# A change to a kernel

A Trainium2 kernel in raw Bass. Each change is traced through the code before it is run; then its result is given, and at the end why.

## The inputs

From the reference program:

~~~python
D_MODEL = 1024
BATCH = 1
SEQ = 256
DEPTH = 2
DEC_BATCH = 1
DEC_SEQ = 1024
PAST_LEN = 256
GRID_W = 64
EPS = 1e-6
ADA_CHUNKS = 6
DN_HEADS = 4
DN_DK = 128
DN_DV = 128
DN_CONV = 3
DN_CHUNK = 64
QK_WIDTH = DN_HEADS * DN_DK
V_WIDTH = DN_HEADS * DN_DV
POOL_WINDOWS = (2, 4, 8, 16)
POOL_GROUPS = 4
POOL_WIDTH = D_MODEL // 2
POOL_GW = POOL_WIDTH // POOL_GROUPS
OFF_Z = 2 * QK_WIDTH + V_WIDTH
OFF_AB = OFF_Z + V_WIDTH
OFF_POOL = OFF_AB + 4 * DN_HEADS
MIX0_IN = OFF_POOL + POOL_WIDTH
HY_WIDTH = D_MODEL
HY_ORDER = 2
HY_SHORT = 3
HY_EMB = 33
HY_BANDS = (HY_EMB - 1) // 2
HY_FFN = 64
HY_MAX_DECAY = math.log(1e-2) / 0.3
HY_MIN_DECAY = math.log(1e-2) / 1.5
FFN_HIDDEN = 2816
FFN_CONV = 3
kernel_name = 'hybrid_deltanet_pool_hyena_diffusion_step'
~~~

The reference program's inputs, by name, type and shape:

~~~text
x_prompt: float32 [1, 256, 1024]
x_sample: float32 [1, 1024, 1024]
state_l0_fwd: float32 [1, 4, 128, 128]
state_l0_bwd: float32 [1, 4, 128, 128]
c: float32 [1, 1024]
c_ctx: float32 [1024]
l0_ada_w: float32 [1024, 6144]
l0_ada_b: float32 [6144]
l0_norm1: float32 [1024]
l0_w_in: float32 [1024, 2576]
l0_dn_conv_w: float32 [3, 1536]
l0_dn_a_log: float32 [2, 4]
l0_dn_dt_bias: float32 [2, 4]
l0_dn_norm_w: float32 [128]
l0_pool_w: float32 [4, 128, 128]
l0_pool_scale: float32 [512]
l0_w_out: float32 [1024, 1024]
l0_norm2: float32 [1024]
l0_ffn_up: float32 [1024, 5632]
l0_ffn_conv_w: float32 [3, 3, 2816]
l0_ffn_conv_b: float32 [2816]
l0_ffn_down: float32 [2816, 1024]
l1_ada_w: float32 [1024, 6144]
l1_ada_b: float32 [6144]
l1_norm1: float32 [1024]
l1_w_in: float32 [1024, 3072]
l1_hy_short_w: float32 [3, 3072]
l1_hy_short_b: float32 [3072]
l1_hy_w1: float32 [33, 64]
l1_hy_b1: float32 [64]
l1_hy_w2: float32 [64, 64]
l1_hy_b2: float32 [64]
l1_hy_w3: float32 [64, 64]
l1_hy_b3: float32 [64]
l1_hy_w4: float32 [64, 4096]
l1_hy_freq: float32 [64]
l1_hy_bias: float32 [2, 1024]
l1_w_out: float32 [1024, 1024]
l1_norm2: float32 [1024]
l1_ffn_up: float32 [1024, 5632]
l1_ffn_conv_w: float32 [3, 3, 2816]
l1_ffn_conv_b: float32 [2816]
l1_ffn_down: float32 [2816, 1024]
final_norm: float32 [1024]
~~~

## The kernel

This version passes the check below. Parts that the changes do not touch are left out, as marked.

~~~python
import math
from contextlib import ExitStack
import concourse.bass as bass
import numpy as np
from concourse import mybir
F32 = mybir.dt.float32
F32R = mybir.dt.float32r
ALU = mybir.AluOpType
ACT = mybir.ActivationFunctionType
AX = mybir.AxisListType
P = 128
D = 1024
KD = D // P
NS, NP_ = 1024, 256
N = NS + NP_
NT = N // P
# ... lines 17 to 23 left out
KH = HIDDEN // P
# ... lines 25 to 47 left out
    sq = np.zeros((P, 8, P))
# ... lines 49 to 61 left out
    inv = np.zeros((4, N))
    for g, w in enumerate(WINDOWS):
        for a, n, _ in GROUPS:
# ... lines 65 to 79 left out
    lo, hi = math.log(1e-2) / 1.5, math.log(1e-2) / 0.3
# ... lines 81 to 115 left out
    def __init__(self, sem, names, rounds=1, before=0):
        self.sem, self.names, self.rounds, self.before = sem, list(names), rounds, before
        self.index = {s: i for i, s in enumerate(self.names)}
        assert len(self.index) == len(self.names)
        self.made = 0
    def at(self, step, round_=0):
        return self.before + round_ * len(self.names) + self.index[step] + 1
    def end(self):
        return self.before + self.rounds * len(self.names)
    def did(self, step, round_=0):
        self.made += 1
        assert self.before + self.made == self.at(step, round_), (self.names, step, round_, self.made)
        return self.sem, 1
def build(nc, A, OUT):
    with ExitStack() as ctx:
        def sem(name):
            return ctx.enter_context(nc.semaphore(name))
        pieces = []
        PS = ctx.enter_context(nc.psum_tensor("PS", [P, 8, 512], F32))
        PSF = PS[:, :, :].rearrange("p b n -> p (b n)")
        class Region:
            def __init__(self, a, b):
                self.a, self.b = a, b
            def take(self, *shape, dtype=F32):
                n = math.prod(shape)
                self.a = -(-self.a // 8) * 8
                assert self.a + n <= self.b, (self.a, n, self.b)
                pieces.append(nc.alloc_sbuf_tensor_at(f"piece{len(pieces)}", [P, n], dtype, offset=BASE + 4 * self.a))
                v = pieces[-1][:, :]
                self.a += n
                if len(shape) == 2:
                    v = v.rearrange("p (a b) -> p a b", b=shape[1])
                if len(shape) == 3:
                    v = v.rearrange("p (a b c) -> p a b c", b=shape[1], c=shape[2])
                return v
# ... lines 151 to 153 left out
        XT_AT, HT_AT, FIX_AT, W_AT = 0, KD * N, 3 * KD * N, 3 * KD * N + 1400
        XT = Region(XT_AT, HT_AT).take(KD, N)
        hr = Region(HT_AT, FIX_AT)
        (HH, HH32), (HL, _) = hr.half(KD, N), hr.half(KD, N)
        fix = Region(FIX_AT, W_AT)
        VC = fix.take(VTILES * P)
        ident = fix.take(P)
        ones = fix.take(P)
        MOD = fix.take(2, 48, 2)
        SCALE_A = fix.take(5, KD, 2)
        eps = fix.take(1)
        CS = fix.take(KD, 2)
        SEL = fix.take(2)
        def vec(name, i=0, n=1):
            return VC[:, VCOL[name] + i:VCOL[name] + i + n]
# ... lines 169 to 174 left out
        used = {}
        def steps(name, names, rounds=1):
            handle, before = used.get(name) or (sem(name), 0)
            s = Steps(handle, names, rounds, before)
            used[name] = handle, s.end()
            return s
        landings = {}
        class Landing:
            def __init__(self, name, count):
                self.sem, self.before = landings.get(name) or (sem(name), 0)
                landings[name] = self.sem, self.before + 16 * count
            def at(self, k):
                return self.sem, self.before + 16 * k
        def ended(eng, *which):
            for s in which:
                eng.wait_ge(s.sem, s.end())
        progs = {"sp": [], "pe": [], "ve": [], "ac": [], "po": []}
        def program(engine):
            def add(f):
                progs[engine].append(f)
                return f
            return add
# ... lines 197 to 227 left out
        def _(pe):
            pe.wait_ge(s_const, 32)
            pe.wait_ge(s_rows, 16 * nvec[0])
            for half in range(2):
                for t in range(3):
                    m = pe.transpose(PS[:, half, t * P:(t + 1) * P], VR[:, 3 * half + t, :], ident)
                m.then_inc(*pe0.did(f"turn{half}"))
        @program("ve")
        def _(ve):
            ve.memset(VR, 0.0).then_inc(*ve0.did("zero_rows"))
            ve.memset(eps, EPS).then_inc(*ve0.did("eps"))
            ve.wait_ge(s_cond, 32)
            ve.tensor_copy(CS.rearrange("p k j -> p j k"), CR).then_inc(*ve0.did("pair"))
            ve.memset(CW, 0.0).then_inc(*ve0.did("blank"))
            ve.wait_ge(s_const, 32)
            ve.tensor_reduce(SEL, ident.rearrange("p (g c) -> p c g", c=P // 4)[:, 0:2, :], AX.X, ALU.add).then_inc(*ve0.did("select"))
            ve.wait_ge(ac0.sem, ac0.at("silu"))
            ve.wait_ge(ve0.sem, ve0.at("blank"))
            ve.tensor_copy(CW[:, :, 0:2], CS).then_inc(*ve00.did("wide"))
        @program("ac")
        def _(ac):
            for half in range(2):
                ac.wait_ge(pe0.sem, pe0.at(f"turn{half}"))
                ac.activation(VC[:, half * 384:(half + 1) * 384], PS[:, half, 0:384], ACT.Copy)\
                    .then_inc(*ac0.did(f"cols{half}"))
            ac.wait_ge(ve0.sem, ve0.at("pair"))
            ac.activation(CS, CS, ACT.Silu).then_inc(*ac0.did("silu"))
# ... lines 255 to 265 left out
                    eng.wait_ge(pe.sem, pe.at("hi", t - slots))
# ... lines 267 to 269 left out
            def turn(eng, t):
                eng.wait_ge(s_x[t % slots], 16 * (t // slots + 1))
                for half, who in ((0, ve), (1, ac)):
                    if t >= len(pairs):
                        eng.wait_ge(who.sem, who.at(("lo", "hi")[half], t - len(pairs)))
                    for k in range(4):
                        kk = 4 * half + k
                        m = eng.transpose(PS[:, bank(t) + half, k * P:(k + 1) * P], XR[t % slots][:, kk * P:(kk + 1) * P], ident)
                    m.then_inc(*pe.did(("lo", "hi")[half], t))
            def low_channels(eng, t):
                eng.wait_ge(pe.sem, pe.at("lo", t))
                eng.tensor_copy(XT[:, 0:4, t * P:(t + 1) * P], PS[:, bank(t), :].rearrange("p (k t) -> p k t", t=P)).then_inc(*ve.did("lo", t))
                eng.wait_ge(ac.sem, ac.at("square", t))
                eng.tensor_reduce(SS[:, t:t + 1], SQX[t % 2], AX.X, ALU.add).then_inc(*ve.did("sum", t))
# ... lines 284 to 286 left out
                    eng.wait_ge(ve.sem, ve.at("sum", t - 2))
                eng.activation(SQX[t % 2], XR[t % slots], ACT.Square).then_inc(*ac.did("square", t))
                eng.wait_ge(pe.sem, pe.at("hi", t))
# ... lines 290 to 305 left out
        def _(sp):
            for n in range(NA):
                for t in ((0, 1, 2), (3, 4, 5), (6, 7), (8, 9))[n]:
                    x_fetch(sp, t)
                src = A["l0_ada_w"].rearrange("(p k) n -> p k n", k=KD)[:, :, n * 512:(n + 1) * 512]
                sp.dma_start(AW[n % RAWS], src).then_inc(s_aw[n % RAWS], 16)
        @program("ac")
        def _(ac):
            for n in range(NT):
                x_high(ac, n)
# ... lines 316 to 345 left out
                    ve.wait_ge(peT0.sem, peT0.at("turn", n - 2))
# ... lines 347 to 359 left out
            ve.tensor_copy(SCALE_A[:, 4], bcast(vec("final_norm", 0, 8), 2)).then_inc(*veM.did("last"))
        prev = [pe0, ve0, ve00, ac0, peA, peT0, veR, veM] + x_steps
        LO_ON_VE = (2, 5, 7)
        W_FREE, HL_END = (W_AT, W_AT + 3 * N), (FIX_AT - 3 * N, FIX_AT)
        def norm(prev, x_ready, squares, which, shift, early, order=range(KD)):
# ... lines 365 to 385 left out
            def _(eng):
                ended(eng, *prev)
                eng.wait_ge(poS.sem, poS.end())
                for t in range(NT):
                    m = eng.matmul(PS[:, 6, t:t + 1], SQ[0][:, t * P:(t + 1) * P], ones[:, 0:1], start=True, stop=True)
                m.then_inc(*pe.did("sum"))
                eng.wait_ge(ve.sem, ve.at("diag"))
                for b, (a, n) in enumerate(CHUNKS):
                    m = eng.matmul(PS[:, 3 + b, 0:n], ones, DIAG[:, a // P:(a + n) // P, :].rearrange("p t c -> p (t c)"), start=True, stop=True)
                m.then_inc(*pe.did("spread"))
# ... lines 396 to 405 left out
                eng.wait_ge(pe.sem, pe.at("sum"))
# ... lines 407 to 418 left out
                eng.wait_ge(ac2.sem, ac2.at("root"))
                eng.reciprocal(SS, SS).then_inc(*ve.did("inv"))
                eng.wait_ge(ve.sem, ve.at("inv"))
# ... lines 422 to 436 left out
            def _(eng):
                for k in range(1, KD):
                    eng.wait_ge(ac.sem, ac.at("sq", k))
                    if k > 1:
                        eng.wait_ge(poS.sem, poS.at(f"add{k - 1}"))
                    eng.tensor_tensor(SQ[0], SQ[0], slot(k), ALU.add).then_inc(*poS.did(f"add{k}"))
                early["po"](eng)
                for k in po_tiles:
                    eng.wait_ge(ac3.sem, ac3.at(f"hi{k}"))
                    eng.tensor_tensor(HL[:, k, :], T[k % 4], HH32[:, k, :], ALU.subtract).then_inc(*po.did(f"lo{k}"))
# ... lines 447 to 465 left out
            def _(eng):
                eng.wait_ge(ve.sem, ve.at("diag"))
                for b, (a, n) in enumerate(CHUNKS):
                    m = eng.matmul(PS[:, 3 + b, 0:n], ones, DIAG[:, a // P:(a + n) // P, :].rearrange("p t c -> p (t c)"), start=True, stop=True)
                m.then_inc(*pe.did("sum"))
# ... lines 471 to 485 left out
                eng.wait_ge(ac2.sem, ac2.at("root"))
                ended(eng, *prev)
                eng.reciprocal(SS, SS).then_inc(*ve.did("inv"))
                eng.wait_ge(ve.sem, ve.at("inv"))
# ... lines 490 to 504 left out
            def _(eng):
                early["po"](eng)
                for k in po_tiles:
                    eng.wait_ge(ac3.sem, ac3.at(f"hi{k}"))
                    eng.tensor_tensor(HL[:, k, :], T[k % 4], HH32[:, k, :], ALU.subtract).then_inc(*po.did(f"lo{k}"))
# ... lines 510 to 520 left out
                        eng.wait_ge(self.po.sem, self.po.at("lo", i - raws))
                        eng.wait_ge(self.ac.sem, self.ac.at("hi", i - raws))
# ... lines 523 to 530 left out
                        eng.wait_ge(self.pe.sem, self.pe.at("used", i - 2))
# ... lines 532 to 535 left out
                    eng.wait_ge(self.ac.sem, self.ac.at("hi", i))
# ... lines 537 to 539 left out
                    eng.wait_ge(self.po.sem, self.po.at("lo", i))
# ... lines 541 to 552 left out
        def mixer_even(before_norm, prev, h_ready, early):
# ... lines 554 to 618 left out
                    eng.wait_ge(peBt.sem, peBt.at("turn", h - 2))
                eng.activation(BR[h % 2], PS[:, 6 + h % 2, 0:256], ACT.Copy).then_inc(*acBr.did("rows", h))
            def modulation(eng):
                eng.wait_ge(peBt.sem, peBt.end())
                for layer, lo, hi, at in ((0, 4 * NA, 48, 0), (1, 0, 4, (48 - 4 * NA) // 4)):
                    for odd in range(2):
                        n = (hi - lo) // 4
                        out = MOD[:, layer, lo:hi].rearrange("p (a b c) j -> p a b c j", b=2, c=2)[:, :, odd]
                        bias = vec(f"l{layer}_ada_b", lo, hi - lo).rearrange("p (a b c) -> p a b c", b=2, c=2)[:, :, odd].unsqueeze(3).to_broadcast([P, n, 2, 2])
# ... lines 628 to 630 left out
                for i in range(1, 2):
                    layer, second = divmod(i, 2)
# ... lines 633 to 635 left out
                for i in range(1, 2):
                    layer, second = divmod(i, 2)
# ... lines 638 to 726 left out
                            eng.wait_ge(acN.sem, acN.at("sq", n))
# ... lines 728 to 768 left out
            def _(eng):
                ended(eng, *prev)
                eng.wait_ge(veZ.sem, veZ.end())
                for i, (kind, g, _) in enumerate(tiles):
# ... lines 773 to 776 left out
                    if 0 <= i - 7 < N_L2:
                        eng.wait_ge(peN.sem, peN.at("s", i - 7))
                        RB, before = RBS[i - 7], i - 8 if i == 14 else i - 9
# ... lines 780 to 790 left out
                    eng.wait_ge(pe.sem, pe.at("used", i))
# ... lines 792 to 823 left out
            def _(eng):
                ended(eng, *prev)
                for i in range(n_t):
                    if i >= 2:
                        ring.lo(eng, i)
            @program("ve")
            def _(eng):
# ... lines 831 to 833 left out
                for g, w in enumerate(WINDOWS):
                    eng.wait_ge(ac.sem, ac.at("p", g))
                    src = UPAD
                    for i in range(doubled[g]):
# ... lines 838 to 841 left out
                        dst, sh = (PA, PB)[i % 2], 1 << i
# ... lines 843 to 858 left out
                for i in range(12):
# ... lines 860 to 866 left out
                        eng.wait_ge(veN.sem, veN.at("inv", i - 3))
# ... lines 868 to 871 left out
                    for k in range(3):
                        wcol = vec("l0_dn_conv_w", 12 * k + pos[kind] + g)
                        src, dst = PAD[:, k:k + PADN - 2], CV[:, 1:PADN - 1]
# ... lines 875 to 903 left out
                eng.tensor_tensor(HL[:, 4 + g, :], PO[:, g, :], HH32[:, 4 + g, :], ALU.subtract).then_inc(*poP.did("lo", g))
# ... lines 905 to 935 left out
            def chunk(it, d):
                first, count = (0, NS // P) if it < NS // P else (NS // P, NP_ // P)
# ... lines 938 to 1041 left out
            def _(eng):
                ended(eng, *part1, *part2)
                eng.wait_ge(s_small, 64)
                for stage, d, it in SCHEDULE:
                    pe, ve, ac, po, bf, cc, c = pe_d[d], ve_d[d], ac_d[d], po_d[d], B[d], C[d], chunk(it, d)
                    v = int(stage[1:]) if stage[1:].isdigit() else 0
                    def tt(step, out, a, b, op):
# ... lines 1049 to 1190 left out
            def _(eng):
                ended(eng, *part3)
                eng.dma_start(ZT[:, :, NS:N], z_dram[:, :, NS:N].rearrange("h p n -> p h n")).then_inc(s_zb, 16)
                load_out(eng, 1)
                eng.dma_start(XT[:, HEADS:KD], spill[:, HEADS:KD]).then_inc(s_spill, 16)
                eng.wait_ge(poH.sem, poH.end())
                eng.dma_start(XT[:, 0:HEADS], spill[:, 0:HEADS]).then_inc(s_zb, 16)
                for i in range(2, KD):
                    load_out(eng, i)
            @program("pe")
            def _(eng):
                ended(eng, *part3)
                def out_step(i, k, first, last):
                    eng.wait_ge(*((poH.sem, poH.at("lo", k)) if k < HEADS else (poP.sem, poP.at("lo", k - 4))))
# ... lines 1205 to 1209 left out
                    eng.wait_ge(acH.sem, acH.at("sq", i))
# ... lines 1211 to 1221 left out
                first, last = HEADS, HEADS - 1
# ... lines 1223 to 1265 left out
            def _(eng):
# ... lines 1267 to 1269 left out
                    eng.wait_ge(acH.sem, acH.at("sq", i))
# ... lines 1271 to 1273 left out
                eng.wait_ge(veH.sem, veH.at("inv"))
# ... lines 1275 to 1278 left out
                def scale(i):
# ... lines 1280 to 1293 left out
                    eng.wait_ge(ring_out.pe.sem, ring_out.pe.at("used", i))
# ... lines 1295 to 1301 left out
            def _(eng):
                ended(eng, *part3)
                ring_out.lo(eng, 1)
                for i in range(HEADS):
                    eng.wait_ge(acHi.sem, acHi.at("hi", i))
                    eng.tensor_tensor(HL[:, i, :], OT[:, i, :], HH32[:, i, :], ALU.subtract).then_inc(*poH.did("lo", i))
                for i in range(2, KD):
                    ring_out.lo(eng, i)
            part4 = [peH, peHb, acH, acHr, acHi, veH, poH]
            def x_ready(eng, k):
                eng.wait_ge(veP.sem, veP.at("p", OUT_ORDER.index(k)))
            return x_ready, OUT_ORDER, part4 + [ring_out.pe, ring_out.ac, ring_out.po, veP]
        def project(weight, w_free, prev, layer, x_back):
            ring = weight_ring(Region(W_AT + 8 * N, ARENA), KD)
# ... lines 1316 to 1318 left out
            def _(eng):
                ended(eng, *w_free)
                for i in range(KD):
                    ring.load(eng, i, wv[:, :, i * P:(i + 1) * P], (KD, P))
            @program("pe")
            def _(eng):
                ended(eng, *prev)
                for i in range(KD):
                    ring.ready(eng, i)
                    if i >= 2:
                        eng.wait_ge(ve.sem, ve.at("p", i - 2))
                    wh, wl = ring.get(i, (KD, P))
                    for k in range(KD):
                        m = product(eng, 3 * (i % 2), (wh[:, k, :], wl[:, k, :]), (HH[:, k], HL[:, k]), k == 0, k == KD - 1)
                    m.then_inc(*ring.pe.did("used", i))
            @program("ac")
            def _(eng):
                ended(eng, *w_free)
                for i in range(KD):
                    ring.hi(eng, i)
            @program("po")
            def _(eng):
                for i in range(KD):
                    ring.lo(eng, i)
            @program("ve")
            def _(eng):
                ended(eng, *prev)
                eng.wait_ge(*x_back)
                for i in range(KD):
                    eng.wait_ge(ring.pe.sem, ring.pe.at("used", i))
                    for a, n, j in GROUPS:
                        at = 1536 * (i % 2) + a
                        eng.scalar_tensor_tensor(XT[:, i, a:a + n], PSF[:, at:at + n], MOD[:, layer, 16 + i, j:j + 1],
                                                 XT[:, i, a:a + n], ALU.mult, ALU.add).then_inc(*ve.did("sp"[j], i))
            def x_ready(eng, k):
                eng.wait_ge(ve.sem, ve.at("p", k))
# ... lines 1355 to 1361 stand in the diff
            CV = [r.take(N) for _ in range(2)]
            GRID = (ROWS + 2) * (GRID_W + 2)
            PAD = r.take(GRID + NP_ + 2)
            items = []
            for j in range(KH):
                items += [("a", j, 0), ("g", j, 0)]
                for g, tiles in enumerate(GROUPS_OF):
                    if j == min(tiles[-1] + (1 if len(tiles) == 3 else 2), KH - 1):
                        items += [("d", g, m) for m in range(4)]
            at = {it: i for i, it in enumerate(items)}
            ring = weight_ring(r, len(items), 1)
            early.update(ac=lambda eng: [ring.hi(eng, i, size(i)) for i in range(2)], po=lambda eng: [ring.lo(eng, i, size(i)) for i in range(2)])
            pe = ring.pe
            NQ, Q_CHUNK = (2 * KH, 4) if layer == 0 else (0, 0)
            if NQ:
                QW, QR = r.take(KD, P), [r.take(P) for _ in range(2)]
                assert r.a <= ARENA - 256
                peQ, peQt = steps("pe_ada", ["rows"], NQ), steps("pe_ada_turn", ["turn"], NQ)
# ... lines 1380 to 1384 left out
            ac = steps("ac_ffn", ["grid", "line", "gelu", "hi"], KH)
            veZ = steps("ve_zeroffn", ["pad"])
            ve = steps("ve_ffn", taps + ["hid"], KH)
            veD = steps("ve_resffn", ["s0", "p0", "s1", "p1"], 4 * len(GROUPS_OF))
            po = steps("po_ffn", ["lo"], KH)
            peD = steps("pe_down", ["half"], 4 * len(GROUPS_OF))
            upv = A[f"l{layer}_ffn_up"].rearrange("(k p) n -> p k n", p=P)
            down = A[f"l{layer}_ffn_down"]
            w_name, b_name = f"l{layer}_ffn_conv_w", f"l{layer}_ffn_conv_b"
            def shape(item):
                return (len(GROUPS_OF[item[1]]), 2 * P) if item[0] == "d" else (KD, P)
# ... lines 1396 to 1398 left out
            def _(eng):
                ended(eng, *before_norm)
                for i, (kind, j, m) in enumerate(items):
# ... lines 1402 to 1408 left out
                    if i and items[i - 1][0] in "ag" and NQ:
# ... lines 1410 to 1413 left out
                        eng.dma_start(QW, A["l1_ada_w"].rearrange("(p k) n -> p k n", k=KD)[:, :, at:at + P]).then_inc(s_aw[2], 16)
            def turn(eng, q):
                eng.wait_ge(acQ.sem, acQ.at("rows", q))
                at_ = P + 2 * (q // 2)
                eng.matmul(PS[:, 6 + q % 2, at_:at_ + 2], QR[q % 2], SEL, start=True, stop=True).then_inc(*peQt.did("turn", q))
            @program("pe")
            def _(eng):
                for i, (kind, j, mp) in enumerate(items):
# ... lines 1422 to 1431 left out
                    if kind in "ag":
                        for k in range(KD):
# ... lines 1434 to 1436 left out
                            if k == KD - 1:
                                m.then_inc(*pe.did("used", i))
# ... lines 1439 to 1449 left out
                    if mp == 0 and j == len(GROUPS_OF) - 1 and NQ:
                        turn(eng, NQ - 1)
                    if mp == 0:
                        eng.wait_ge(po.sem, po.at("lo", tiles[-1]))
                    before = [q for q in range(i) if items[q][0] in "ag"][-1]
                    rnd = 4 * j + mp
                    for half in range(2):
                        if items[i - 1][0] != "d":
                            eng.wait_ge(*((ac.sem, ac.at("line", items[before][1])) if half == 0 else (ve.sem, ve.at("hid", items[before][1]))))
                        else:
                            eng.wait_ge(veD.sem, veD.at(f"p{half}", rnd - 1))
                        for n, tl in enumerate(tiles):
                            (hh, _), (hl, _) = HIDS[tl % SLOTS]
                            cs = slice(half * P, (half + 1) * P)
# ... lines 1464 to 1466 left out
                    m.then_inc(*pe.did("used", i))
            @program("ac")
            def _(eng):
                ended(eng, *prev)
                eng.wait_ge(veZ.sem, veZ.end())
                for i, (kind, j, m) in enumerate(items):
                    if kind in "ag" and NQ:
                        q = quarter(kind, j)
                        eng.wait_ge(peQ.sem, peQ.at("rows", q))
                        if q >= 2:
                            eng.wait_ge(peQt.sem, peQt.at("turn", q - 2))
                        eng.activation(QR[q % 2], PS[:, 6 + q % 2, 0:P], ACT.Copy).then_inc(*acQ.did("rows", q))
                    if kind == "a":
                        eng.wait_ge(pe.sem, pe.at("used", i))
# ... lines 1481 to 1483 left out
                        eng.activation(inner, psum(0, NS).rearrange("p (r c) -> p r c", c=GRID_W), ACT.Copy).then_inc(*ac.did("grid", j))
                        eng.activation(PAD[:, GRID + 1:GRID + 1 + NP_], PSF[:, NS:N], ACT.Copy).then_inc(*ac.did("line", j))
                        ring.hi(eng, i + 2, size(i + 2))
                        eng.wait_ge(ve.sem, ve.at("line2", j))
                        eng.activation(CV[j % 2], CV[j % 2], ACT.Gelu_apprx_tanh).then_inc(*ac.did("gelu", j))
                    elif kind == "g":
                        ring.hi(eng, i + 2, size(i + 2))
# ... lines 1491 to 1501 stand in the diff
                        (_, hh), (hl, _) = HIDS[j % SLOTS]
                        eng.tensor_tensor(hl, CV[j % 2], hh, ALU.subtract).then_inc(*po.did("lo", j))
            @program("ve")
            def _(eng):
                ended(eng, *prev)
                eng.memset(PAD, 0.0).then_inc(*veZ.did("pad"))
                for i, (kind, j, mp) in enumerate(items):
                    if kind == "d" and j == len(GROUPS_OF) - 1 and mp == 0 and NQ:
                        eng.wait_ge(peQt.sem, peQt.end())
                        for odd in range(2):
                            out = MOD[:, 1, Q_CHUNK:48].rearrange("p (a b) j -> p a b j", b=2)[:, :, odd]
                            bias = vec("l1_ada_b", Q_CHUNK, NQ).rearrange("p (a b) -> p a b", b=2)[:, :, odd]
                            two = PS[:, 6 + odd, P:P + NQ].rearrange("p (a j) -> p a j", j=2)
                            eng.tensor_tensor(out, two, bcast(bias, 2), ALU.add).then_inc(*veQ.did(f"mod{odd}"))
# ... lines 1516 to 1520 left out
                        for i_ in (2, 3):
                            eng.tensor_tensor(SCALE_A[:, i_], SCALE_A[:, i_], bcast(vec(f"l1_norm{i_ - 1}", 0, 8), 2), ALU.mult).then_inc(*veQ.did(f"scale{i_}"))
                    if kind == "a":
# ... lines 1524 to 1526 left out
                            eng.wait_ge(po.sem, po.at("lo", j - 2))
                        eng.wait_ge(ac.sem, ac.at("line", j))
                        for k in range(9):
                            w = vec(w_name, k * KH + j)
                            src = grid[:, k // 3:k // 3 + ROWS, k % 3:k % 3 + GRID_W]
                            if k == 0:
                                eng.tensor_scalar(acc, src, w, vec(b_name, j), ALU.mult, ALU.add).then_inc(*ve.did("grid0", j))
# ... lines 1534 to 1536 left out
                        for k in range(3):
                            w = vec(w_name, (3 + k) * KH + j)
                            src, dst = PAD[:, GRID + k:GRID + k + NP_], CV[j % 2][:, NS:N]
                            if k == 0:
                                eng.tensor_scalar(dst, src, w, vec(b_name, j), ALU.mult, ALU.add).then_inc(*ve.did("line0", j))
                            else:
                                eng.wait_ge(ve.sem, ve.at(f"line{k - 1}", j))
                                eng.scalar_tensor_tensor(dst, src, w, dst, ALU.mult, ALU.add).then_inc(*ve.did(f"line{k}", j))
                    elif kind == "g":
                        eng.wait_ge(ac.sem, ac.at("gelu", j))
                        eng.wait_ge(pe.sem, pe.at("used", i))
                        eng.tensor_tensor(CV[j % 2], CV[j % 2], psum(3, N), ALU.mult).then_inc(*ve.did("hid", j))
                    else:
                        rnd = 4 * j + mp
                        for half in range(2):
                            eng.wait_ge(*((pe.sem, pe.at("used", i)) if half else (peD.sem, peD.at("half", rnd))))
                            mm = 2 * mp + half
                            for a, n, c in GROUPS:
                                at_ = 1536 * half + a
                                eng.scalar_tensor_tensor(XT[:, mm, a:a + n], PSF[:, at_:at_ + n], MOD[:, layer, 40 + mm, c:c + 1],
                                                         XT[:, mm, a:a + n], ALU.mult, ALU.add).then_inc(*veD.did("sp"[c] + str(half), rnd))
# ... lines 1558 to 1567 stand in the diff
        JOBS = [(c, order) for c in range(NCH) for order in range(2)]
        MAGIC = 1.5 * 2.0 ** 23
        TWO_PI_HI = 6.28125
        TWO_PI_LO = 2 * math.pi - TWO_PI_HI
        def row(ap, a, n):
            return ap[:, a:a + n, :].rearrange("p a c -> p (a c)")
        def pair(ap, a, b, n=1):
# ... lines 1575 to 1606 left out
        def unfold(eng, run, K, a, b, m, th, out, dst):
# ... lines 1608 to 1639 left out
        def mixer_hyena(before_norm, prev, h_ready, early):
# ... lines 1641 to 1652 left out
            PADN = N + 4
            ring_from = r.a
            ring_at, r.a = Region(r.a, r.a + 5 * 1024), r.a + 5 * 1024
            PAD, CV = r.take(PADN), [r.take(PADN) for _ in range(2)]
# ... lines 1657 to 1663 left out
            filt_dram = {"s": nc.dram_tensor("filters_s", (len(JOBS), P, 17, HC), F32, kind="Internal").ap(),
                         "p": nc.dram_tensor("filters_p", (len(JOBS), P, 5, HC), F32, kind="Internal").ap()}
# ... lines 1666 to 1680 left out
            for g in "sp":
                T = T_OF[g]
# ... lines 1683 to 1707 left out
            def wait_bank(eng, st, step, rnd):
                q = place[(id(st), step, rnd)]
                if q >= 2:
                    who, what, when = small[q - 2]
# ... lines 1712 to 1721 left out
            def _(eng):
# ... lines 1723 to 1737 left out
                for n in range(n_t + 1):
# ... lines 1739 to 1743 left out
                    if n in LEAF_AT:
                        f = LEAF_AT[n]
                        for q, (g, l) in enumerate(ALL_LEAVES):
                            if q == BEFORE_TURN:
                                store_tokens(n - 1)
                            buf, stored, _ = leaf_slot(f, g, l)
# ... lines 1750 to 1760 left out
                                eng.wait_ge(veF[g].sem, veF[g].at("bias", 2 * c - 1))
# ... lines 1762 to 1770 left out
            def _(eng):
# ... lines 1772 to 1782 left out
                def tap(f, g, b):
                    c, order = JOBS[f]
# ... lines 1785 to 1809 left out
                def turn(n):
                    eng.wait_ge(veW.sem, veW.at("c2", n))
                    for tt in range(NT):
                        at = 1 + tt * P + (2 if tt >= NS // P else 0)
                        m = eng.transpose(PS[:, 3 * (n % 2) + tt // 4, (tt % 4) * P:(tt % 4 + 1) * P], CV[n % 2][:, at:at + P], ident)
                    m.then_inc(*peT.did("t", n))
# ... lines 1816 to 1851 left out
            def _(eng):
# ... lines 1853 to 1860 left out
                def leaf(f, g, l):
# ... lines 1862 to 1865 left out
                    buf, stored, count = leaf_slot(f, g, l)
# ... lines 1867 to 1897 left out
                        eng.wait_ge(ring.pe.sem, ring.pe.at("used", n))
# ... lines 1899 to 1910 left out
            def _(eng):
                ended(eng, *prev)
                for n in range(2, n_t):
                    ring.lo(eng, n)
            @program("ve")
            def _(eng):
# ... lines 1917 to 1931 left out
                    eng.scalar_tensor_tensor(ARG[half], TMP[half], -TWO_PI_HI, ARG[half], ALU.mult, ALU.add).then_inc(*ve.did("hi", i))
                    eng.wait_ge(ve.sem, ve.at("hi", i))
                    if i >= 2:
                        eng.wait_ge(acM.sem, acM.at("sin", i - 2))
                    eng.scalar_tensor_tensor(red[half], TMP[half], -TWO_PI_LO, ARG[half], ALU.mult, ALU.add).then_inc(*ve.did("lo", i))
                    eng.wait_ge(ve.sem, ve.at("lo", i))
                    eng.tensor_scalar(red[half], red[half], 3.1415925, -3.1415925, ALU.min, ALU.max).then_inc(*ve.did("clamp", i))
                def taps(g, f):
                    ve, K, T, tn = veF[g], KB[g], TB[g], T_OF[g]
                    order = JOBS[f][1]
# ... lines 1942 to 1948 left out
                            eng.tensor_tensor(K[0:1, 0, :], K[0:1, 0, :], BIAS[0:1, order, :], ALU.add).then_inc(*ve.did("bias", f))
                            eng.wait_ge(ve.sem, ve.at("bias", f))
# ... lines 1951 to 1954 left out
                for n in range(n_t + 1):
# ... lines 1956 to 1962 left out
                    if n < n_t:
# ... lines 1964 to 1967 left out
                        for k in range(3):
                            wcol = vec("l1_hy_short_w", 24 * k + col)
                            src, dst = PAD[:, k:k + PADN - 2], CV[n % 2][:, 1:PADN - 1]
# ... lines 1971 to 2028 left out
            def wait_conv_bank(eng, g, k, kind, l):
# ... lines 2030 to 2034 left out
                elif k:
                    before = max(l_ for l_ in LEAVES[g] if bank_of(g, "i", l_) == bank_of(g, kind, l))
# ... lines 2037 to 2049 left out
                eng.wait_ge(ring.pe.sem, ring.pe.at("used", n_t - 2))
# ... lines 2051 to 2070 left out
            def start_tree(eng, k):
                c, order = QUEUE[k]
# ... lines 2073 to 2115 left out
            def _(eng):
# ... lines 2117 to 2121 left out
                def turn(k):
                    c = QUEUE[k][0]
                    for g in "ps":
                        eng.wait_ge(veU[g].sem, veU[g].at("gate", k))
                    for half in range(2):
                        if k == turns[-1]:
                            eng.wait_ge(veO.sem, veO.at(f"lo{half}", c - 1))
                        for tt in range(NT):
                            m = eng.transpose(PS[:, 3 * half + tt // 4, (tt % 4) * P:(tt % 4 + 1) * P], XB[k][:, tt, half * P:(half + 1) * P], ident)
                        m.then_inc(*peO.did(f"t{half}", c))
# ... lines 2132 to 2176 left out
            def _(eng):
                for rnd in range(nj):
                    for g in "ps":
                        K, T = KB2[rnd % 2][g], TB2[rnd % 2][g]
                        for a in LEAVES[g][::2]:
                            kr, ki, tr, ti = quarters(K, T, a)
                            eng.wait_ge(veC[g].sem, veC[g].at(taken(g, a + 1), rnd))
                            eng.tensor_tensor(kr, kr, ti, ALU.subtract).then_inc(*smC[g].did(f"re{a}", rnd))
                            eng.tensor_tensor(ki, ki, tr, ALU.add).then_inc(*smC[g].did(f"im{a}", rnd))
            @program("ve")
            def _(eng):
# ... lines 2188 to 2207 left out
                def gate(g, k, last, scale):
                    order = QUEUE[k][1]
                    dst = XB[k] if order else Z[k % 2]
# ... lines 2211 to 2213 left out
                    eng.scalar_tensor_tensor(row(dst, f, n), row(TB2[k % 2][g], 0, n), scale, row(XB[k], f, n), ALU.mult, ALU.mult).then_inc(*veU[g].did("gate", k))
                for k in range(nj):
# ... lines 2216 to 2222 left out
                    K, T, TP_ = KB2[k % 2]["s"], TB2[k % 2]["s"], TB2[k % 2]["p"]
# ... lines 2224 to 2231 left out
            done = [peO, acO, veO, veT] + [x[g] for x in (peZ, peI, acC, veC, smC, veU) for g in "sp"]
            x_ready, part3 = project(A["l1_w_out"], done, done, 1, (s_x, 32))
            return x_ready, done + part3
        before, early = prev, {}
        prev, h_ready = first_norm(prev, mod(0, 0), early)
        x_ready, order, prev = mixer_even(before, prev, h_ready, early)
        x_ready, prev = ffn_layer(0, x_ready, prev, order)
# ... lines 2239 to 2327 stand in the diff
        def _(eng):
            for f in progs["sp"]:
                f(eng)
        @block.tensor
        def _(eng):
            for f in progs["pe"]:
                f(eng)
        @block.vector
        def _(eng):
            for f in progs["ve"]:
                f(eng)
        @block.scalar
        def _(eng):
            for f in progs["ac"]:
                f(eng)
        @block.gpsimd
        def _(eng):
            for f in progs["po"]:
                f(eng)
_OUTS = {"y_prompt": (1, NP_, D), "y_sample": (1, NS, D), "new_f": (1, HEADS, P, P), "new_b": (1, HEADS, P, P)}
def kernel(**inputs):
# ... lines 2349 to 2351 left out
    arrays, A, OUT = {}, {}, {}
    for name, a in {**inputs, **constants()}.items():
        a = np.ascontiguousarray(a)
        arrays[f"in_{name}"] = a
        A[name] = nc.dram_tensor(f"in_{name}", a.shape, mybir.dt.from_np(a.dtype), kind="ExternalInput").ap()
    for name, shape in _OUTS.items():
        OUT[name] = nc.dram_tensor(f"out_{name}", shape, F32, kind="ExternalOutput").ap()
    build(nc, A, OUT)
    r = run_bass_kernel_spmd(nc, [arrays], core_ids=[0])
    return tuple(r.results[0][f"out_{name}"] for name in _OUTS)
~~~

## The check

Each version is built for the chip and then run in the instruction-level simulator with its race detector on. The run must end, and the outputs must be finite and agree with the reference within bounds. A version can fail by a data race, a semaphore race, a deadlock, NaN or inf, wrong values, a read of memory that it has not written, or a refusal by the build. The simulator fills memory that was never written with NaN and refuses most reads of bytes that still belong to an earlier tile.

## Change 1, to the kernel above

~~~diff
--- before.py
+++ after.py
@@ -1355,7 +1355,7 @@
             return x_ready, [ring.pe, ring.ac, ring.po, ve]
         GROUPS_OF = [list(range(3 * g, 3 * g + 3)) for g in range(6)] + [[18, 19], [20, 21]]
         SLOTS = 4
-        def conv_glu(layer, before_norm, prev, h_ready, early):
+        def conv_glu(layer, before_norm, prev, h_ready, early, tail=None):
             r = Region(W_AT, ARENA)
             HIDS = [(r.half(N), r.half(N)) for _ in range(SLOTS)]
             ring_at = r
@@ -1491,11 +1491,20 @@
                         eng.wait_ge(ve.sem, ve.at("hid", j))
                         eng.activation(HIDS[j % SLOTS][0][0], CV[j % 2], ACT.Copy).then_inc(*ac.did("hi", j))
                     else:
+                        if tail and j == len(GROUPS_OF) - 1 and m:
+                            if m == 1:
+                                eng.wait_ge(pe.sem, pe.at("used", at[("g", KH - 1, 0)]))
+                            for k in (2 * m - 2, 2 * m - 1):
+                                x_ready(eng, k)
+                                tail.square_and_gain(eng, k)
                         ring.hi(eng, i + 2, size(i + 2))
             @program("po")
             def _(eng):
                 ended(eng, *prev)
                 for i, (kind, j, m) in enumerate(items):
+                    if tail and kind == "d" and j == len(GROUPS_OF) - 1 and m:
+                        for k in (2 * m - 2, 2 * m - 1):
+                            tail.add(eng, k)
                     ring.lo(eng, i + 2, size(i + 2))
                     if kind == "g":
                         eng.wait_ge(ac.sem, ac.at("hi", j))
@@ -1558,10 +1567,10 @@
             def x_ready(eng, k):
                 eng.wait_ge(veD.sem, veD.at(f"p{k % 2}", 4 * (len(GROUPS_OF) - 1) + k // 2))
             return x_ready, [peD, ring.pe, ring.ac, ring.po, ac, veZ, ve, veD, po] + ([peQ, peQt, acQ, veQ] if NQ else [])
-        def ffn_layer(layer, x_ready, prev, order=range(KD)):
+        def ffn_layer(layer, x_ready, prev, order=range(KD), tail=None):
             before, early = prev, {}
             prev, h_ready = norm(prev, x_ready, W_FREE, 2 * layer + 1, mod(layer, 3), early, order)
-            return conv_glu(layer, before, prev, h_ready, early)
+            return conv_glu(layer, before, prev, h_ready, early, tail)
         T_OF = {"s": NS // P, "p": NP_ // P}
         FIRST = {"s": 0, "p": NS // P}
         LEAVES = {"s": range(8), "p": range(2)}
@@ -2239,89 +2248,105 @@
         before, early = prev, {}
         prev, h_ready = norm(prev, x_ready, HL_END, 2, mod(1, 0), early)
         x_ready, prev = mixer_hyena(before, prev, h_ready, early)
-        x_ready, prev = ffn_layer(1, x_ready, prev)
+        class FinalRows:
+            def __init__(self):
+                h = Region(HT_AT, FIX_AT)
+                self.SQ = [h.take(N) for _ in range(KD)]
+                self.ac = steps("ac_final_norm", ["sq", "gain"], KD)
+                self.po = steps("po_final_norm", [f"add{k}" for k in range(1, KD - 1)])
+            def square_and_gain(self, eng, k):
+                eng.activation(self.SQ[k], XT[:, k, :], ACT.Square).then_inc(*self.ac.did("sq", k))
+                eng.wait_ge(self.ac.sem, self.ac.at("sq", k))
+                eng.activation(XT[:, k, :], XT[:, k, :], ACT.Identity, bias=0.0, scale=vec("final_norm", k)).then_inc(*self.ac.did("gain", k))
+            def add(self, eng, k):
+                if k:
+                    eng.wait_ge(self.ac.sem, self.ac.at("sq", k))
+                    if k > 1:
+                        eng.wait_ge(self.po.sem, self.po.at(f"add{k - 1}"))
+                    eng.tensor_tensor(self.SQ[0], self.SQ[0], self.SQ[k], ALU.add).then_inc(*self.po.did(f"add{k}"))
+        final_rows = FinalRows()
+        x_ready, prev = ffn_layer(1, x_ready, prev, tail=final_rows)
         def store(prev, x_ready):
             r = Region(W_AT, ARENA)
-            OR = [r.take(D) for _ in range(4)]
-            GAIN, RS = r.take(D), r.take(NT)
-            h = Region(HT_AT, FIX_AT)
-            SQ = h.take(KD, N)
+            OR = [r.take(D) for _ in range(NT)]
+            RS = r.take(NT)
+            SQ, acn, poS = final_rows.SQ, final_rows.ac, final_rows.po
             pairs, SUMS = (0, 2, 4), 6
             EARLY = len(pairs)
+            PARTS = [(0, 4), (4, NT)]
             pe = steps("pe_out", ["lo", "hi"], NT)
             ve = steps("ve_out", ["lo"], NT)
             ac = steps("ac_out", ["hi"], NT)
-            po = steps("po_out", ["gain"], NT)
-            acn, acr = steps("ac_final_norm", ["sq"], KD), steps("ac_final_root", ["root"])
-            poS = steps("po_final_norm", [f"add{k}" for k in range(1, KD)])
-            pen, ven = steps("pe_final_norm", ["sum"]), steps("ve_final_norm", ["inv"])
-            s_gain = sem("gain_landed")
-            s_o = [sem(f"stored{i}") for i in range(len(OR))]
-            def wait_room(eng, t):
-                if t >= len(OR):
-                    eng.wait_ge(s_o[t % len(OR)], 16 * (t // len(OR)))
+            acr = steps("ac_final_root", [f"root{b}" for b in range(len(PARTS))])
+            pen = steps("pe_final_norm", [f"sum{b}" for b in range(len(PARTS))])
+            ven = steps("ve_final_norm", ["add"] + [f"inv{b}" for b in range(len(PARTS))])
+            s_o = sem("stored")
+            def sums(eng, b):
+                for tt in range(*PARTS[b]):
+                    m = eng.matmul(PS[:, SUMS, tt:tt + 1], SQ[0][:, tt * P:(tt + 1) * P], ones[:, 0:1], start=True, stop=True)
+                m.then_inc(*pen.did(f"sum{b}"))
+            def turn(eng, t, half):
+                for k in range(4):
+                    m = eng.transpose(PS[:, pairs[t % EARLY] + half, k * P:(k + 1) * P], XT[:, 4 * half + k, t * P:(t + 1) * P], ident)
+                m.then_inc(*pe.did(("lo", "hi")[half], t))
             @program("pe")
             def _(eng):
                 ended(eng, *prev)
+                eng.wait_ge(acn.sem, acn.at("gain", 3))
+                turn(eng, 0, 0)
+                eng.wait_ge(ven.sem, ven.at("add"))
+                sums(eng, 0)
+                eng.wait_ge(acn.sem, acn.end())
+                turn(eng, 0, 1)
+                for t in range(1, EARLY):
+                    for half in range(2):
+                        turn(eng, t, half)
+                sums(eng, 1)
+                for t in range(EARLY, NT):
+                    for half, who in ((0, ve), (1, ac)):
+                        eng.wait_ge(who.sem, who.at(("lo", "hi")[half], t - EARLY))
+                        turn(eng, t, half)
+            @program("ve")
+            def _(eng):
+                eng.wait_ge(acn.sem, acn.at("sq", KD - 1))
+                eng.wait_ge(poS.sem, poS.end())
+                eng.tensor_tensor(SQ[0], SQ[0], SQ[KD - 1], ALU.add).then_inc(*ven.did("add"))
                 for t in range(NT):
-                    if t == EARLY:
-                        eng.wait_ge(poS.sem, poS.end())
-                        for tt in range(NT):
-                            m = eng.matmul(PS[:, SUMS, tt:tt + 1], SQ[:, 0, tt * P:(tt + 1) * P], ones[:, 0:1], start=True, stop=True)
-                        m.then_inc(*pen.did("sum"))
-                    for half, who in ((0, ve), (1, ac)):
-                        if t >= EARLY:
-                            eng.wait_ge(who.sem, who.at(("lo", "hi")[half], t - EARLY))
-                        for k in range(4):
-                            m = eng.transpose(PS[:, pairs[t % EARLY] + half, k * P:(k + 1) * P], XT[:, 4 * half + k, t * P:(t + 1) * P], ident)
-                        m.then_inc(*pe.did(("lo", "hi")[half], t))
-            @program("ve")
-            def _(eng):
-                eng.wait_ge(acr.sem, acr.end())
-                eng.reciprocal(RS, RS).then_inc(*ven.did("inv"))
-                eng.wait_ge(ven.sem, ven.end())
-                eng.wait_ge(s_gain, 16)
+                    for b, (first, _) in enumerate(PARTS):
+                        if t == (0, 1)[b]:
+                            eng.wait_ge(acr.sem, acr.at(f"root{b}"))
+                            part = RS[:, slice(*PARTS[b])]
+                            eng.reciprocal(part, part).then_inc(*ven.did(f"inv{b}"))
+                        if t == first:
+                            eng.wait_ge(ven.sem, ven.at(f"inv{b}"))
+                    eng.wait_ge(pe.sem, pe.at("lo", t))
+                    eng.tensor_scalar(OR[t][:, 0:512], PS[:, pairs[t % EARLY], :], RS[:, t:t + 1], None, ALU.mult).then_inc(*ve.did("lo", t))
+            @program("ac")
+            def _(eng):
+                for k in (KD - 2, KD - 1):
+                    x_ready(eng, k)
+                    final_rows.square_and_gain(eng, k)
                 for t in range(NT):
-                    eng.wait_ge(pe.sem, pe.at("lo", t))
-                    wait_room(eng, t)
-                    eng.scalar_tensor_tensor(OR[t % len(OR)][:, 0:512], PS[:, pairs[t % EARLY], :], RS[:, t:t + 1], GAIN[:, 0:512], ALU.mult, ALU.mult)\
-                        .then_inc(*ve.did("lo", t))
-            @program("ac")
-            def _(eng):
-                for k in range(KD):
-                    x_ready(eng, k)
-                    eng.activation(SQ[:, k, :], XT[:, k, :], ACT.Square).then_inc(*acn.did("sq", k))
-                eng.wait_ge(pen.sem, pen.end())
-                eng.activation(RS, PS[:, SUMS, 0:NT], ACT.Sqrt, scale=1.0 / D, bias=eps).then_inc(*acr.did("root"))
-                eng.wait_ge(ven.sem, ven.end())
-                for t in range(NT):
+                    for b, (first, _) in enumerate(PARTS):
+                        if t == (0, 1)[b]:
+                            eng.wait_ge(pen.sem, pen.at(f"sum{b}"))
+                            eng.activation(RS[:, slice(*PARTS[b])], PS[:, SUMS, slice(*PARTS[b])], ACT.Sqrt, scale=1.0 / D, bias=eps).then_inc(*acr.did(f"root{b}"))
+                        if t == first:
+                            eng.wait_ge(ven.sem, ven.at(f"inv{b}"))
                     eng.wait_ge(pe.sem, pe.at("hi", t))
-                    wait_room(eng, t)
-                    eng.activation(OR[t % len(OR)][:, 512:1024], PS[:, pairs[t % EARLY] + 1, :], ACT.Identity, bias=0.0, scale=RS[:, t:t + 1])\
+                    eng.activation(OR[t][:, 512:1024], PS[:, pairs[t % EARLY] + 1, :], ACT.Identity, bias=0.0, scale=RS[:, t:t + 1])\
                         .then_inc(*ac.did("hi", t))
             @program("po")
             def _(eng):
-                for k in range(1, KD):
-                    eng.wait_ge(acn.sem, acn.at("sq", k))
-                    if k > 1:
-                        eng.wait_ge(poS.sem, poS.at(f"add{k - 1}"))
-                    eng.tensor_tensor(SQ[:, 0, :], SQ[:, 0, :], SQ[:, k, :], ALU.add).then_inc(*poS.did(f"add{k}"))
-                eng.wait_ge(s_gain, 16)
-                for t in range(NT):
-                    eng.wait_ge(ac.sem, ac.at("hi", t))
-                    out = OR[t % len(OR)][:, 512:1024]
-                    eng.tensor_tensor(out, out, GAIN[:, 512:1024], ALU.mult).then_inc(*po.did("gain", t))
+                final_rows.add(eng, KD - 2)
             @program("sp")
             def _(eng):
-                ended(eng, *prev)
-                eng.dma_start(GAIN, A["final_norm"].partition_broadcast(P)).then_inc(s_gain, 16)
                 for t in range(NT):
                     eng.wait_ge(ve.sem, ve.at("lo", t))
-                    eng.wait_ge(po.sem, po.at("gain", t))
+                    eng.wait_ge(ac.sem, ac.at("hi", t))
                     dst = OUT["y_sample"][0, t * P:(t + 1) * P, :] if t < NS // P else OUT["y_prompt"][0, t * P - NS:(t + 1) * P - NS, :]
-                    eng.dma_start(dst, OR[t % len(OR)]).then_inc(s_o[t % len(OR)], 16)
-                for i, done in enumerate(s_o):
-                    eng.wait_ge(done, 16 * len(range(i, NT, len(OR))))
+                    eng.dma_start(dst, OR[t]).then_inc(s_o, 16)
+                eng.wait_ge(s_o, 16 * NT)
         store(prev, x_ready)
         block = ctx.enter_context(nc.Block())
         @block.sync
~~~

### Trace

1. Hunks in order.
   - `conv_glu` and `ffn_layer` gain `tail=None`.
   - The FFN `ac` program, in d items of the last group with m = 1..3, gains `x_ready` and `tail.square_and_gain` for k = 2m-2 and 2m-1. This touches XT, SQ (at HT_AT) and `ac_final_norm`.
   - The FFN `po` program gains `tail.add`, touching SQ[0] and `po_final_norm`.
   - `FinalRows` is new: eight N-float SQ rows, `["sq","gain"]` × 8, and add1..add6.
   - `store` is rewritten: ten OR tiles, no GAIN, no room waits, one `s_o`, and row sums split into `PARTS = [(0, 4), (4, NT)]`. It uses PSUM banks 0–5 and 6, RS, and `root0/1`, `sum0/1`, `add/inv0/inv1`.

2. Build-time `did` order.
   - `ac_final_norm` runs k = 0,1 (m=1), 2,3 (m=2), 4,5 (m=3), then 6,7 in `store`. Each is sq then gain, so the end is 16 and `at("sq", 7)` = 15.
   - `po_final_norm`: add(0) does nothing, add1..add5 come from the FFN, and add6 from `final_rows.add(eng, KD - 2)`. The end is 6, matching the names.
   - `ve_final_norm`: add, inv0 at t=0, inv1 at t=1. `ac_final_root`: root0 at t=0, root1 at t=1. `pe_out`: lo0, hi0, lo1, and so on. The asserts hold.

3. Does `x_ready` exist inside the FFN `ac` function? The programs run in the final block, after `def x_ready` in `conv_glu` is bound, so the name resolves to the right function. `at` is the items dictionary. Lines 1481–1483 are left out and are not guessed at.

4. Can the early waits deadlock? With KH = 22, groups 6 and 7 both come after g21, so the items end d6 m0..3, d7 m0..3.
   - At d7 m1, `ac` waits for g21 used and for p0, p1 of round 28, which is d7 m0. The hi and lo parts of d7 m0, m1 and m2 were issued by items up to d7 m0, since each issues i+2. PE can finish d7 m0.
   - At m=2 the wait is for round 29 (d7 m1), at m=3 for round 30 (d7 m2), and in `store` k = 6,7 wait for round 31. The weights are ready each time.
   - `po` waits for sq1 before its lo of d7 m3. `ac` reaches sq1 without needing that lo. No cycle.

5. SQ overlays the first KD·N floats of the H region. In `conv_glu` its readers are the up-projection matmuls, and the last is g21. `eng.wait_ge(pe.sem, pe.at("used", at[("g", KH - 1, 0)]))` precedes the first square. The d matmuls read HIDS in the W region, so the overlay is ordered.

6. Does the in-place gain meet an XT writer or reader? Channel tile k gets its last addition in round 28 + k//2, the value `x_ready` waits for. The gain waits for its own sq. PE's `turn(eng, 0, 0)` reads tiles 0–3 after `gain` 3, and every later turn follows `acn.end()`. The square reads x before the gain, so y = x·gain/rms is kept. `vec("final_norm", k)` is a [P,1] scale filled at the start.

7. Sum chain: add1 waits for sem 3, which includes sq0. Each later add waits for the previous add and its sq. VectorE waits for sq7 (15) and for add6 before writing SQ[0]. PE waits for `ven.at("add")` before `sums(eng, 0)`. Closed.

8. Space and reuse: ten OR tiles are 10240 floats, the four HIDS pairs' footprint if a half takes N floats (`half` is left out), and RS adds ten. `conv_glu` then places its ring, CV and PAD beyond HIDS in the same region, so it fits. VectorE's first OR write follows root0, which follows sum0, which follows PE's `ended(eng, *prev)`. ScalarE's follows the same chain. With one OR per t, the removed `wait_room` is not needed. The removed `s_gain` goes with GAIN. `s_o` is awaited only at its full 160.

9. Banks 0–5: turns for t = 0,1,2 fill pairs 0/1, 2/3, 4/5. t=3 waits for `lo` 0 and `hi` 0 before banks 0 and 1. VectorE reads even banks, ScalarE odd ones. The last turn, t=9, waits for t=6. Closed.

10. Bank 6: `sums(eng, 0)` writes columns 0..3 and increments sum0. ScalarE then runs root0, reading `PS[:, SUMS, slice(*PARTS[b])]`, columns 0..3 of bank 6. PE meanwhile needs only `acn.end()`, runs turn(0,1) and both halves of t=1 and t=2 (20 transposes), then `sums(eng, 1)` writes columns 4..9 of the same bank on all partitions. What makes sums(1) wait for root0?

11. Waits on PE between sums(0) and sums(1): only `acn.end()`, value 16, reached by gain7. ScalarE issues gain7 before root0, so it proves nothing about root0. The first wait depending on root0 is `who.at("lo", t - EARLY)` at t=3, after sums(1). The pair is unordered. The columns are disjoint, but the Trainium skill's PSUM page says a TensorE write and a ScalarE read collide on the same bank × quadrant even at different columns, and raise `PSUM_COLLISION`. The 20 transposes make overlap unlikely in time but are no semaphore. The old code summed all ten columns before its single root.

12. Does root1 meet anything? It waits for sum1 and no later PE write touches bank 6. In RS, root1 writes columns 4..9 while VectorE reads 0..3, all SBUF and disjoint. inv1 precedes t=4 on both readers.

13. Weighing: the values, counts and waits hold, and no deadlock or space fault appears. The one fault is the missing order between root0's read of bank 6 and sums(1)'s write to it. A detector working by order and bank would report it. One looking only at bytes or at actual overlap could let it through. The forecast is a data race in the form of a PSUM bank conflict, with real doubt about that granularity.

Verdict before the run: it fails with a data race (chance of passing: 32 in 100).

### Result

The version failed with a data race.

~~~text
PsumBankConflict: PSUM bank conflict (core 0): PE WRITE(PS) and the earlier Activation READ(PS) both use PSUM bank 6, partitions 0-31, and nothing orders them: the earlier instruction is Activation instruction #1533 and engine PE is only synchronized with Activation instructions through #1532.
Prior Instruction I-31164 : ACT Activation wait:S[pe_final_norm]>=1 out=[dt.float32@piece239_288_set:[[10, 128], [1, 4]]] in=[dt.float32@PS_set+3072:[[4096, 128], [1, 4]], dt.float32@piece8_57_set:[[1, 128], [1, 1]], 0.0009765625, 0] func=ActivationFunctionType.Sqrt  update:S[ac_final_root]++1
Current Instruction I-22346 :  PE Matmult out=[dt.float32@PS_set+3076:[[4096, 128], [1, 1]]] in=[dt.float32@piece5_54_set:[[128, 128], [1, 1]], dt.float32@piece197_246_set+512:[[1280, 128], [1, 128]]] start_tensor_calc=True stop_tensor_calc=True tile_size=(128, 128) tile_position=(0, 0) 
~~~

## Trying a fix

Step 11 found it: Activation #1533 is `root0`, reading bank 6 from `PS_set+3072`; PE's write at `PS_set+3076`, column 4, starts `sums(eng, 1)`. PE is synchronized only through #1532, before the root. The repair puts `root0` before that write.

~~~diff
--- before.py
+++ after.py
@@ -2302,4 +2302,5 @@
                     for half in range(2):
                         turn(eng, t, half)
+                eng.wait_ge(acr.sem, acr.at("root0"))
                 sums(eng, 1)
                 for t in range(EARLY, NT):
~~~

The new wait orders all six second-part matmuls after ScalarE's read of bank 6. It closes no cycle: `root0` needs only `sum0`, already issued by PE, and ScalarE's gains need nothing later from PE. `root1` still waits for `sum1`, and no later write touches bank 6. No count or space changes. The remaining risk is a fault in the early squares or the OR overlay that the first stop hid; the recounted waits make that unlikely. Chance of passing: 90 in 100.

The patched version passed the check.

The run confirms that a wait for `root0` before `sums(eng, 1)` satisfies the check; the patched version was not run on a chip. The patch cures the fault and keeps the split sums. It gives up any overlap of the second sums with `root0`. PE's turns from t = 3 on get no new dependence on `root0`: the first of them already waits for `lo` 0, which follows `inv0` and so `root0`. Bank 7, which the printed `store` code leaves unused, could have held part 1 instead.

## Why change 1 failed

The Trainium skill's PSUM page states the rule by bank × quadrant: a TensorE write and a ScalarE read there need an order, even on disjoint columns. The older store summed all ten columns before its one root, so nothing wrote the bank after the read.

On a chip (not run) an overlap would raise `PSUM_COLLISION` and can return wrong root inputs. Twenty transposes stand between, but they are no ordering, and a table load before `Sqrt` could delay the read.

The trace in hindsight. The forecast before the first run was right, by the true cause. Steps 10 and 11 decided it, and both hold. Step 11's "make overlap unlikely in time" is a guess, since it leaves out a possible activation table load before `Sqrt`. The result settles step 13's doubt: the checker works by bank and order, not by bytes alone. Step 8 hedged on the left-out `half`; the region that holds HH and HL, two halves of KD × N, is exactly 2 × KD × N floats, which supports N floats each. Step 3 left lines 1481–1483 unread. The patched version supports the closed steps as far as the simulator goes.

To carry over. When one PSUM result that was written once and read once is split into parts, check that each TensorE write of another part into that bank × quadrant is ordered against the other engine's read of the earlier part, whether before it or after it, or give each part its own bank or its own quadrants; disjoint columns do not help.
